# A change to a kernel

A Trainium2 kernel in Tile. Each change is traced through the code before it is run; then its result is given, and at the end why.

## The inputs

From the reference program:

~~~python
D_MODEL = 1024
BATCH = 1
SEQ = 256
DEPTH = 2
GRID_W = 64
CTX_LEN = 256
HEAD_DIM = 64
N_EVEN = (DEPTH + 1) // 2
N_ODD = DEPTH // 2
ROPE_THETA = 10000.0
EPS = 1e-6
ATTN_SCALE = HEAD_DIM ** -0.5
A_HEADS = 8
A_KV_HEADS = 2
A_WINDOW = 128
A_BLOCK = 128
B_HEADS = 8
B_WIN_H = 8
B_WIN_W = 16
C_HEADS = 8
C_KV_HEADS = 2
C_BLOCK = 128
D_CH = 512
HY_ORDER = 2
HY_SHORT = 3
HY_BANDS = 16
HY_EMB = 1 + 2 * HY_BANDS
HY_FFN = 64
HY_MAX_DECAY = math.log(1e-2) / 0.3
HY_MIN_DECAY = math.log(1e-2) / 1.5
A_Q = A_HEADS * HEAD_DIM
A_KV = A_KV_HEADS * HEAD_DIM
B_W = B_HEADS * HEAD_DIM
C_Q = C_HEADS * HEAD_DIM
C_KV = C_KV_HEADS * HEAD_DIM
EVEN_SPLIT = (A_Q, A_KV, A_KV, B_W, B_W, B_W)
ODD_SPLIT = (C_Q, C_KV, C_KV, 3 * D_CH)
EVEN_IN = A_Q + 2 * A_KV + 3 * B_W
ODD_IN = C_Q + 2 * C_KV + 3 * D_CH
EVEN_OUT = A_Q + B_W
ODD_OUT = C_Q + D_CH
N_EXPERTS = 16
N_GROUPS = 4
EXPERTS_PER_GROUP = N_EXPERTS // N_GROUPS
TOP_K = 2
D_EXPERT = 512
F32 = jnp.float32
~~~

The reference program's inputs, by name, type and shape:

~~~text
x: float32 [1, 256, 1024]
c: float32 [1, 1024]
ctx: float32 [1, 256, 1024]
c_ctx: float32 [1024]
w_ada: float32 [2, 1024, 6144]
b_ada: float32 [2, 6144]
norm_g: float32 [2, 2, 1024]
final_g: float32 [1024]
w_in_even: float32 [1, 1024, 2304]
w_out_even: float32 [1, 1024, 1024]
a_sink: float32 [1, 8]
b_rpb: float32 [1, 8, 15, 31]
w_in_odd: float32 [1, 1024, 2304]
w_out_odd: float32 [1, 1024, 1024]
c_qnorm: float32 [1, 64]
c_knorm: float32 [1, 64]
hy_short_w: float32 [1, 3, 1536]
hy_short_b: float32 [1, 1536]
hy_w1: float32 [1, 33, 64]
hy_b1: float32 [1, 64]
hy_f1: float32 [1, 64]
hy_w2: float32 [1, 64, 64]
hy_b2: float32 [1, 64]
hy_f2: float32 [1, 64]
hy_w3: float32 [1, 64, 2048]
hy_b3: float32 [1, 2048]
hy_bias: float32 [1, 2, 512]
w_router: float32 [1024, 16]
b_router: float32 [16]
moe_wg: float32 [2, 16, 1024, 512]
moe_wu: float32 [2, 16, 1024, 512]
moe_wd: float32 [2, 16, 512, 1024]
~~~

## The kernel

This version passes the check below. Parts that the changes do not touch are left out, as marked.

~~~python
import math
from contextlib import ExitStack
from itertools import chain
import numpy as np
import concourse.bass as bass
import concourse.tile as tile
from concourse import mybir
from concourse.bass import ds
from concourse.masks import make_identity
from concourse._compat import with_exitstack
F32 = mybir.dt.float32
F32R = mybir.dt.float32r
BF = mybir.dt.bfloat16
# ... lines 14 to 20 left out
P = 128
D = 1024
KD = 8
EPS = 1e-6
NEG = -1e30
NE = 16
RING, EXTRA = 7, 5
SLOTS = (96, 96)
# ... lines 29 to 33 left out
def _layout(parts):
    at, off = {}, 0
    for name, n in parts:
        at[name] = (off, n)
        off += n
    return at, off
CONST_AT, CONST_N = _layout([
    ("cos", 256), ("sin", 256), ("tri", 256), ("colm", 64), ("upper", 128),
    ("iota", 128), ("tok", 8), ("base", 16), ("rev", 16),
# ... lines 43 to 51 left out
def const_arrays():
# ... lines 53 to 79 left out
    put("iota", np.tile(q, (P, 1)))
# ... lines 81 to 113 left out
def prep(inp):
# ... lines 115 to 119 left out
    out["rows"] = np.concatenate([
# ... lines 121 to 135 left out
    aq = we[:, :512].reshape(D, 2, 4, 64).transpose(0, 2, 1, 3).reshape(D, 512)
# ... lines 137 to 139 left out
    ao = wo[:512].reshape(2, 4, 64, D).transpose(1, 0, 2, 3).reshape(512, D)
# ... lines 141 to 145 left out
    cq = wi[:, :512].reshape(D, 2, 4, 64).transpose(0, 2, 1, 3).reshape(D, 512)
    out["w_in_o"] = np.concatenate([wi[:, 768:1792], wi[:, 512:768], cq, wi[:, 1792:]], 1)
    wo = g["w_out_odd"][0]
    co = wo[:512].reshape(2, 4, 64, D).transpose(1, 0, 2, 3).reshape(512, D)
# ... lines 150 to 155 left out
    out["final_g"] = g["final_g"].reshape(1, D)
# ... lines 157 to 159 left out
    return {k: np.ascontiguousarray(v) for k, v in out.items()}
_INS = ["xin", "rows", "adab", "w_ada", "w_in_e", "w_out_e", "sinkb", "rpb", "w_in_o", "w_out_o", "hyw",
        "w_router", "final_g", "moe_wg", "moe_wu", "moe_wd", "consts", "hyc"]
class Stream:
    def __init__(self, nc, main, specs):
        self.nc, self.specs = nc, specs
        self.pools = {"main": main, "extra": None}
        self.held = {"main": [], "extra": []}
# ... lines 168 to 174 stand in the diff
            if self.pools[key] is None:
                return
            pool, bufs = self.pools[key]
            h = self.held[key]
# ... lines 179 to 185 stand in the diff
        self.ahead()
        t = self.tiles[self.used]
        self.used += 1
        return t
@with_exitstack
def tile_hybrid_flow(ctx, tc, xin, rows, adab, w_ada, w_in_e, w_out_e, sinkb, rpb, w_in_o, w_out_o, hyw,
                     w_router, final_g, moe_wg, moe_wu, moe_wd, consts, hyc, out, dbg=None, cap=128):
    nc = tc.nc
    V, S, G, T, SY = nc.vector, nc.scalar, nc.gpsimd, nc.tensor, nc.sync
    dbg = dbg or {}
    keep = ctx.enter_context(tc.tile_pool(name="keep", bufs=1))
    ring = ctx.enter_context(tc.tile_pool(name="ring", bufs=RING))
# ... lines 198 to 200 left out
    dram = ctx.enter_context(tc.tile_pool(name="dram", bufs=1, space=DRAM))
    def phase(kind):
# ... lines 203 to 206 left out
        bank["bufs"] = dict(acc=2, s=3, tp=2, y=1) if kind[0] == "p" else dict(acc=4, s=0, tp=2, y=2)
    def btile(shape, tag, name):
        return bank["pool"].tile(shape, F32, tag=tag, name=name, bufs=bank["bufs"][tag])
    def acc(name):
        return btile([P, 512], "acc", name)
    def stile(name):
        return btile([P, 512], "s", name)
    def tpt(name):
        return btile([P, 4, P], "tp", name)
# ... lines 216 to 218 left out
    mrow = dram.tile([2, 6, 2, D], F32, name="mrow")
    h2d = [dram.tile([512, D], F32, name="h2d0"), dram.tile([256, D], F32, name="h2d1")]
    caps = [min(cap, n) for n in SLOTS]
    over_tiles = [-(-(TT - c) // P) for TT, c in zip((512, 256), caps)]
    ybuf = [dram.tile([NE * n + 1, D], F32, name=f"ybuf{l}") for l, n in enumerate(SLOTS)]
    yover = [dram.tile([NE * n * P + 1, D], F32, name=f"yover{l}") for l, n in enumerate(over_tiles)]
    kspec = dram.tile([2, 2, 256, 512], F32, name="kspec")
    rows_sb = keep.tile([ROW_N, P], F32, name="rows_sb")
    SY.dma_start(rows_sb, rows)
    xr = keep.tile([P, 4, D], F32, name="xr")
    xv = xin.rearrange("(i p) d -> p i d", p=P)
    cst = keep.tile([P, CONST_N], F32, name="cst")
    def cc(name):
        o, n = CONST_AT[name]
        return cst[:, o : o + n]
    ident = keep.tile([P, P], F32, name="ident")
    make_identity(nc, ident)
# ... lines 236 to 241 left out
    wr = keep.tile([P, KD, NE], F32, name="wr")
# ... lines 243 to 254 left out
    def wtiles(ap, c0, c1, moe=False):
# ... lines 256 to 259 left out
        for k in range(0, v.shape[1], per):
            key = "main"
            if moe:
                key = "main" if nm[0] % (RING + EXTRA) < RING else "extra"
                nm[0] += 1
            r.append((v[:, k : k + per], [P, per, n], key))
        return r
    def ada_specs(l, parts, halves=(0, 1)):
        return sum([wtiles(w_ada[l], q * D + h * 512, q * D + h * 512 + 512) for q in parts for h in halves], [])
    def moe_specs(l):
        r = []
        for e in range(NE + 1):
            if e < NE:
                r += wtiles(moe_wg[l, e], 0, DE, True)
            if e:
                r += wtiles(moe_wd[l, e - 1], 0, D, True)
            if e < NE:
# ... lines 277 to 289 left out
    until_moe0 = len(specs)
# ... lines 291 to 295 left out
    W = Stream(nc, (ring, RING), specs)
    def first():
        ps0 = tpt("ps0")
        T.transpose(ps0[:, 0, 0:ROW_N], rows_sb, ident[:ROW_N, :ROW_N])
# ... lines 300 to 305 left out
    def ada_bias(l, part, pool):
        t = pool.tile([P, 4, P], F32, name=f"ab{l}_{part}", tag="ab", bufs=2)
        G.dma_start(t[:, 0:2], adab[l, part])
        if part in (1, 4):
            G.dma_start(t[:, 2:4], adab[l, 6 + part // 4])
        return t
    def g_ada(l, part, pool, cols=None, vs=(), halves=(0, 1), bias=None):
        t = bias if bias is not None else ada_bias(l, part, pool)
        for half in halves:
            ps = stile(f"ada{l}_{part}_{half}")
            for k in range(KD):
                if k % 4 == 0:
                    w = W.get()
# ... lines 319 to 325 left out
            if part in (1, 4):
                V.scalar_tensor_tensor(dst, dst, 1.0, t[:, 2 + half], op0=ALU.add, op1=ALU.mult)
            if cols is not None:
                yield
            if cols is not None:
                pt = tpt(f"adat{l}_{part}_{half}")
                T.transpose(pt[:, 0], dst, ident)
# ... lines 333 to 342 left out
        for _ in g:
# ... lines 344 to 350 left out
        for _ in side:
# ... lines 352 to 366 left out
        S.activation(rs, ss, AF.Sqrt, bias=epsc, scale=1.0 / D)
# ... lines 368 to 376 left out
        T.matmul(o, al, bh, start=first, stop=False)
        T.matmul(o, ah, bl, start=False, stop=False)
        T.matmul(o, ah, bh, start=False, stop=last)
# ... lines 380 to 400 left out
    class Splits:
        def __init__(self, tiles, n, lead=2, pool_lo=True):
# ... lines 403 to 415 left out
        def fill(self):
            while len(self.queue) <= self.lead:
                g = next(self.src, None)
                if g is None:
                    break
                self.queue.append(g)
# ... lines 422 to 424 left out
    def split_tiles(n, count):
        sp = Splits((W.get() for _ in range(count)), n, 0)
        for _ in range(4 * count):
# ... lines 428 to 478 left out
    def rope(dst, src, pool, nm, n=1):
# ... lines 480 to 487 left out
        G.tensor_tensor(dst, v3(t1), v3(sh), op=ALU.add)
    def g_attend(pool, chunks):
# ... lines 490 to 515 left out
        def weights(u):
# ... lines 517 to 531 left out
            for h in range(2):
                for j in range(n):
                    at = slice(j * w, j * w + w)
# ... lines 535 to 539 left out
        def scale(u):
# ... lines 541 to 546 left out
            for h in range(2):
                for j in range(n):
                    at = slice(j * w, j * w + w)
                    V.tensor_scalar_mul(pr[:, h, at], pr[:, h, at], ls[:, h, j : j + 1])
        def turn(u):
# ... lines 552 to 555 left out
            at = slice(u["qi"] * P, u["qi"] * P + P)
            for h in range(2):
                tp = tpt(f"tp{h}")
# ... lines 559 to 592 left out
    def g_out(l, pool, oh, ol, gate, tiles, ws, k0, lead=2):
        sp = ws if isinstance(ws, Splits) else Splits(ws, 512, lead, pool_lo=False)
# ... lines 595 to 609 left out
    def g_h2(l, i, ti, a, pool, g2, sh2, lg, parts=None):
        h2 = pool.tile([P, D], F32, name=f"h2_{l}_{i}", tag="h2", bufs=4 if l == 0 else 2)
        ss = small.tile([P, 1], F32, name=f"ssm{l}_{i}", tag="ss", bufs=4)
        S.activation(h2, xr[:, ti], AF.Square, accum_out=ss)
        rs = small.tile([P, 1], F32, name=f"rsm{l}_{i}", tag="rs", bufs=4)
        S.activation(rs, ss, AF.Sqrt, bias=epsc, scale=1.0 / D)
        yield
        V.reciprocal(rs, rs)
        V.scalar_tensor_tensor(h2, xr[:, ti], rs, g2[:, a], op0=ALU.mult, op1=ALU.mult)
        G.tensor_add(h2, h2, sh2[:, a])
        S.dma_start(h2d[l][i * P : (i + 1) * P, :], h2)
        yield
        hT = pool.tile([P, KD, P], F32, name=f"h2T_{l}_{i}", tag="h2T", bufs=2)
        for q in range(2):
            tp = tpt(f"h2p{l}_{i}_{q}")
            for k in range(4):
                T.transpose(tp[:, k], h2[:, (q * 4 + k) * P : (q * 4 + k + 1) * P], ident)
            S.activation(hT[:, 4 * q : 4 * q + 4], tp, AF.Copy)
        yield
        for k in range(KD):
            T.matmul(lg[:, i * NE : (i + 1) * NE], hT[:, k], wr[:, k], start=(k == 0), stop=(k == KD - 1))
        if parts:
            rest = pool.tile([P, D], F32, name=f"h2r{l}_{i}", tag="h2r")
            S.activation(parts[:, 0, i], h2, AF.Copy)
            V.tensor_sub(rest, h2, parts[:, 0, i])
            S.activation(parts[:, 1, i], rest, AF.Copy)
            G.tensor_sub(parts[:, 2, i], rest, parts[:, 1, i])
        yield
    def gather(l, dst, idx):
        G.indirect_dma_start(out=dst, out_offset=None, in_=h2d[l], in_offset=bass.IndirectOffsetOnAxis(ap=idx, axis=0),
                             bounds_check=h2d[l].shape[0] - 1, oob_is_err=False)
    def g_route(l, pool, lg, r):
        NT = 4 if l == 0 else 2
        TT = NT * P
        C = caps[l]
        n16 = NT * NE
# ... lines 646 to 648 left out
        def kt(name, shape=None, dt=F32, bufs=1):
            return pool.tile(shape or [P, n16], dt, name=f"{name}{l}", tag=name, bufs=bufs)
        rt = kt
# ... lines 652 to 654 left out
        V.tensor_add(i3(sel), i3(s), sb_bc[:, 8:24].unsqueeze(1).to_broadcast([P, NT, NE]))
        revb = cc("rev")[:, 0:4].unsqueeze(1).to_broadcast([P, NT * 4, 4])
        def first_max(val, mname, ohname):
# ... lines 658 to 660 left out
            V.tensor_tensor(v4(oh), v4(val), bc4(m), op=ALU.is_equal)
            V.tensor_tensor(v4(oh), v4(oh), revb, op=ALU.mult)
            r = rt("rmax", [P, NT * 4])
            V.reduce_max(r, v4(oh), axis=AX.X)
            V.tensor_tensor(v4(oh), v4(oh), bc4(r), op=ALU.is_equal)
            return m, oh
        m1, oh1 = first_max(sel, "m1", "oh1")
        sel2 = rt("sel2")
        V.scalar_tensor_tensor(sel2, oh1, NEG, sel, op0=ALU.mult, op1=ALU.add)
        m2, oh2 = first_max(sel2, "m2", "oh2")
        gs = rt("gs", [P, NT * 4])
        V.tensor_add(gs, m1, m2)
# ... lines 673 to 675 left out
        V.reduce_max(gm, g3(gs), axis=AX.X)
        go = rt("go", [P, NT * 4])
        V.tensor_tensor(g3(go), g3(gs), gb(gm), op=ALU.is_equal)
        V.tensor_tensor(g3(go), g3(go), cc("rev")[:, 0:4].unsqueeze(1).to_broadcast([P, NT, 4]), op=ALU.mult)
        V.reduce_max(gm, g3(go), axis=AX.X)
        V.tensor_tensor(g3(go), g3(go), gb(gm), op=ALU.is_equal)
        A = rt("A")
        V.tensor_add(A, oh1, oh2)
        V.tensor_tensor(v4(A), v4(A), bc4(go), op=ALU.mult)
# ... lines 685 to 687 left out
        pp = tpt(f"pos{l}")
        for i in range(NT):
            o = pp[:, 0, i * NE : (i + 1) * NE]
            for j in range(i):
                T.matmul(o, ones_b, Ab[:, j * NE : (j + 1) * NE], start=(j == 0), stop=False)
            T.matmul(o, upper_b, Ab[:, i * NE : (i + 1) * NE], start=(i == 0), stop=True)
        for i in range(NT):
            T.matmul(pp[:, 1, 0:NE], ones_b, Ab[:, i * NE : (i + 1) * NE], start=(i == 0), stop=(i == NT - 1))
        pos = rt("pos", [P, n16 + NE])
        posm = kt("posm")
        V.scalar_tensor_tensor(posm, pp[:, 0, 0:n16], 1.0, A, op0=ALU.add, op1=ALU.mult)
        V.tensor_scalar_add(posm, posm, -1.0)
        S.activation(pos[:, 0:n16], pp[:, 0, 0:n16], AF.Copy)
        S.activation(pos[:, n16:], pp[:, 1, 0:NE], AF.Copy)
# ... lines 702 to 704 left out
        V.reduce_sum(den, i3(comb), axis=AX.X)
        V.reciprocal(den, den)
        V.tensor_tensor(i3(comb), i3(comb), den.unsqueeze(2).to_broadcast([P, NT, NE]), op=ALU.mult)
        tab = kt("tab", [P, NT, NE, 6], BF)
        tb3 = tok_b.rearrange("p (i a) -> p i a", a=2)[:, 0:NT]
        for a in range(2):
            G.tensor_copy(tab[:, :, :, a], tb3[:, :, a : a + 1].to_broadcast([P, NT, NE]))
        G.tensor_copy(tab[:, :, :, 2:3], cc("one").unsqueeze(1).unsqueeze(2).to_broadcast([P, NT, NE, 1]))
        cb = kt("cb", dt=BF)
# ... lines 714 to 718 left out
        def one_hot(hp, pos_of, off, i, bufs):
            hot = hp.tile([P, P], BF, name=f"hot{l}", tag="hot", bufs=bufs)
            if off:
                hf = hp.tile([P, P], F32, name=f"hotf{l}", tag="hotf", bufs=1)
                V.tensor_scalar(hf, cc("iota"), float(off), pos_of(i), op0=ALU.add, op1=ALU.is_equal)
                V.tensor_copy(hot, hf)
            else:
                V.tensor_scalar(hot, cc("iota"), pos_of(i), None, op0=ALU.is_equal)
            return hot
        ids = kt("ids", [P, NE], I32)
        csl = kt("csl", [P, NE])
        def unpack(src, n, idst, cdst, hp):
            f = hp.tile([P, NE], F32, name=f"idf{l}", tag="idf", bufs=1)[:, 0:n]
            V.tensor_scalar(f, src[:, :, 2], -4096.0, 4096.0, op0=ALU.mult, op1=ALU.add)
            V.tensor_add(f, f, src[:, :, 0])
            V.tensor_add(f, f, src[:, :, 1])
            V.tensor_copy(idst, f)
            V.tensor_copy(f, src[:, :, 5])
            V.tensor_add(f, f, src[:, :, 4])
            V.tensor_add(cdst, f, src[:, :, 3])
        def group(es):
            idp = tpt(f"ids{l}_{es[0]}")
            for e in es:
                for i in range(NT):
                    hot = one_hot(pool, lambda i: posm[:, i * NE + e : i * NE + e + 1], 0, i, 4)
                    o = 6 * (e - es[0])
                    T.matmul(idp[:, 0, o : o + 6], hot, tab[:, i, e], start=(i == 0), stop=(i == NT - 1))
            n = len(es)
            at = slice(es[0], es[0] + n)
            unpack(idp[:, 0, 0 : 6 * n].rearrange("p (e a) -> p e a", a=6), n, ids[:, at], csl[:, at], pool)
        def rest():
            eb = kt("eb", [P, 2, NT])
            pq = kt("pq", [P, 2, NT])
            tmp = rt("rtmp")
            for a, oh in enumerate((oh1, oh2)):
                V.tensor_tensor(v4(oh), v4(oh), bc4(go), op=ALU.mult)
                V.tensor_mul(tmp, pos[:, 0:n16], oh)
                V.reduce_sum(pq[:, a], i3(tmp), axis=AX.X)
                V.tensor_tensor(i3(tmp), i3(oh), cc("base").unsqueeze(1).to_broadcast([P, NT, NE]), op=ALU.mult)
                V.reduce_sum(eb[:, a], i3(tmp), axis=AX.X)
            inm = kt("inm", [P, 2, NT])
            V.tensor_scalar(inm, pq, C - 0.5, None, op0=ALU.is_lt)
            ri = kt("ri", [P, 2, NT])
            rowi = keep.tile([P, 2 * NT], I32, name=f"rowi{l}")
# ... lines 763 to 768 stand in the diff
            cmi = kt("cmi", [P, 1], I32)
            V.tensor_copy(cmi, cmx)
            r.update(eb=eb, pq=pq, inm=inm, ri=ri, rowi=rowi, cmi=cmi)
        yield
        if l == 0:
# ... lines 774 to 794 stand in the diff
        C, N = caps[l], SLOTS[l]
        yb, yv = ybuf[l], yover[l]
        i3 = lambda t: t.rearrange("p (i e) -> p i e", i=NT)
        posm, tab, ids, csl, one_hot = (r[n] for n in ("posm", "tab", "ids", "csl", "one_hot"))
        lctx = tc.tile_pool(name=f"ml{l}", bufs=1, reuse_waits="tile")
        lp = lctx.__enter__()
        if l == 0:
            gts = [lp.tile([P, D], F32, name=f"gt{l}_{b}", tag=f"gt{b}") for b in range(2)]
            for t in gts:
                G.memset(t, 0.0)
            gather(l, gts[0][0:N], ids[0:N, 0:1])
        def halves(e):
            return [lp.tile([P, KD, N], F32R, name=f"{t}{l}_{e}", tag=t, bufs=2) for t in ("th", "tl")]
        def tokens(e):
            gt = gts[e % 2]
            if e + 1 < NE:
                gather(l, gts[(e + 1) % 2][0:N], ids[0:N, e + 1 : e + 2])
            yield
            th, tl = halves(e)
            new.append((th, tl))
            for q in range(2):
                if q:
                    yield
                tp = tpt(f"gp{l}_{e}_{q}")
                for k in range(4):
                    T.transpose(tp[:, k, 0:N], gt[0:N, (q * 4 + k) * P : (q * 4 + k + 1) * P], ident[0:N, 0:N])
                S.activation(th[:, q * 4 : q * 4 + 4], tp[:, :, 0:N], AF.Copy)
                V.tensor_sub(tl[:, q * 4 : q * 4 + 4], tp[:, :, 0:N], th[:, q * 4 : q * 4 + 4].bitcast(F32))
        def tokens_pe(e):
            hot = [one_hot(lp, lambda i: posm[:, i * NE + e : i * NE + e + 1], 0, i, 4) for i in range(NT)]
            idp = tpt(f"ids{l}_{e}")
            for i in range(NT):
                T.matmul(idp[:, 0, 0:6], hot[i], tab[:, i, e], start=(i == 0), stop=(i == NT - 1))
            V.reduce_sum(csl[:, e : e + 1], idp[:, 0, 3:6], axis=AX.X)
            yield
            th, tl = halves(e)
            new.append((th, tl))
            for q in range(2):
                if q:
                    yield
                tp = tpt(f"gp{l}_{e}_{q}")
                for k in range(4):
                    at = slice((q * 4 + k) * P, (q * 4 + k + 1) * P)
                    for j in range(3):
                        for i in range(NT):
                            T.matmul(tp[:, k, 0:N], parts[:, j, i, at], hot[i][:, 0:N], start=(j == 0 and i == 0), stop=(j == 2 and i == NT - 1))
                S.activation(th[:, q * 4 : q * 4 + 4], tp[:, :, 0:N], AF.Copy)
                V.tensor_sub(tl[:, q * 4 : q * 4 + 4], tp[:, :, 0:N], th[:, q * 4 : q * 4 + 4].bitcast(F32))
        def widen(th, tl, o, ahead=None, at=()):
            for k, hi, lo in split_tiles(512, 2):
                mm3(o[0:N], th[:, k], tl[:, k], hi, lo, k == 0, k == KD - 1)
                if ahead and k in at:
                    next(ahead, None)
        def inner(e, gu, out):
            he = lp.tile([P, DE], F32, name=f"he{l}_{e}", tag="he", bufs=1)
            S.activation(he[0:N], gu[0][0:N], AF.Silu)
            V.tensor_mul(he[0:N], he[0:N], gu[1][0:N])
            yield
# ... lines 853 to 860 stand in the diff
            yield
        def down(e, hh, hl, ahead, at):
            yp = [ypt(f"y{l}_{e}_{b}") for b in range(2)]
            for n, hi, lo in split_tiles(D, 2):
                k, b = n // 2, n % 2
# ... lines 866 to 881 stand in the diff
        run(take(0))
        prev = None
        for e in range(NE + 1):
            if l == 0 and e in (0, 3, 7, 11):
                r["group"](list(range(2, 6) if e == 0 else range(e + 3, min(e + 7, NE))))
            hid = []
            hidden = inner(e - 1, prev, hid) if e else iter(())
            ahead = take(e + 1) if e + 1 < NE else iter(())
            if e < NE:
                cur = new.pop()
# ... lines 892 to 903 stand in the diff
        W.ahead()
        over = nc.values_load(cmi[0:1, 0:1], min_val=0, max_val=TT)
        n_over = over_tiles[l]
        with tc.If(over > C):
            if l == 0:
                gt, ft = gts
            else:
                spare = m1.tile([P, 3, D], F32, name="spare", tag="h2parts")
                gt, ft = spare[:, 0], spare[:, 1]
            G.memset(gt, 0.0)
            with tc.For_i(0, NE, 1) as e:
                pe = lp.tile([P, NT, 1], F32, name=f"fpe{l}", tag="fpe", bufs=1)
                V.tensor_copy(pe, i3(posm)[:, :, ds(e, 1)])
                tab_e = lp.tile([P, NT, 6], tab.dtype, name=f"ftab{l}", tag="ftab", bufs=1)
                V.tensor_copy(tab_e.unsqueeze(2), tab[:, :, ds(e, 1), :])
                for sl in range(n_over):
                    fid = tpt(f"fid{l}_{sl}")
                    for i in range(NT):
                        hot = one_hot(lp, lambda i: pe[:, i], C + sl * P, i, 4)
                        T.matmul(fid[:, 0, 0:6], hot, tab_e[:, i], start=(i == 0), stop=(i == NT - 1))
                    fi = lp.tile([P, 1], I32, name=f"ffi{l}", tag="ffi", bufs=1)
                    fc = lp.tile([P, 1], F32, name=f"ffc{l}", tag="ffc", bufs=1)
                    r["unpack"](fid[:, 0, 0:6].rearrange("p (e a) -> p e a", a=6), 1, fi, fc, lp)
                    gather(l, gt, fi[:, :1])
                    th = ft.rearrange("p (k t) -> p k t", k=KD)
                    for q in range(2):
                        tp = tpt(f"fgp{l}_{q}")
                        for k in range(4):
                            T.transpose(tp[:, k], gt[:, (q * 4 + k) * P : (q * 4 + k + 1) * P], ident)
                        S.activation(th[:, q * 4 : q * 4 + 4], tp, AF.Copy)
                    gu = [acc(f"fgu{l}_{a}") for a in range(2)]
                    for a, ww in enumerate((moe_wg, moe_wu)):
                        for k in range(KD):
                            w = wsp.tile([P, DE], F32, name=f"fw{l}", tag="whi")
                            SY.dma_start(w, ww[l, ds(e, 1), k * P : (k + 1) * P, :].rearrange("a p n -> (a p) n"))
                            T.matmul(gu[a], th[:, k], w, start=(k == 0), stop=(k == KD - 1))
                    he = lp.tile([P, DE], F32, name=f"fhe{l}", tag="he", bufs=1)
                    S.activation(he, gu[0], AF.Silu)
                    V.tensor_mul(he, he, gu[1])
# ... lines 943 to 949 stand in the diff
                    for b in range(2):
                        for k in range(4):
                            w = wsp.tile([P, DE], F32, name=f"fwd{l}", tag="whi")
                            SY.dma_start(w, moe_wd[l, ds(e, 1), k * P : (k + 1) * P, b * 512 : b * 512 + 512].rearrange("a p n -> (a p) n"))
                            T.matmul(yp[b], hT[:, k], w, start=(k == 0), stop=(k == 3))
                        at = slice(b * 512, b * 512 + 512)
                        if l == 0:
                            V.tensor_scalar_mul(yo[:, at], yp[b], fc)
                        else:
                            V.scalar_tensor_tensor(yo[:, at], yp[b], fc, gate5[:, 0, at], op0=ALU.mult, op1=ALU.mult)
                    SY.dma_start(yv[ds(e * (n_over * P) + sl * P, P), :], yo)
            V.tensor_scalar(inm, inm, -1.0, 1.0, op0=ALU.mult, op1=ALU.add)
            V.tensor_scalar_add(pq, pq, -float(C) - NE * n_over * P)
            V.scalar_tensor_tensor(ri, eb, float(n_over * P), pq, op0=ALU.mult, op1=ALU.add)
            V.tensor_mul(ri, ri, inm)
# ... lines 965 to 971 stand in the diff
            SY.dma_start(dbg[name], t)
    def g_filters(pool, hc, hw):
        def hk(name):
            o, n = HY_AT[name]
            return hc[:, o - 1024 : o - 1024 + n]
        def sin_layer(dst, ps, f, b, nm):
            a = pool.tile([64, 256], F32, name="sa" + nm, tag="sa", bufs=1)
            q = pool.tile([64, 256], F32, name="sq" + nm, tag="sqq", bufs=1)
            V.tensor_scalar(a, ps, rcol(b)[0:64], rcol(f)[0:64], op0=ALU.add, op1=ALU.mult)
            V.tensor_scalar(q, a, 1.0 / (2 * math.pi), MAGIC, op0=ALU.mult, op1=ALU.add)
            V.tensor_scalar_add(q, q, -MAGIC)
            for c in TWO_PI:
                V.scalar_tensor_tensor(a, q, -c, a, op0=ALU.mult, op1=ALU.add)
# ... lines 985 to 1001 left out
        for o in range(2):
            fil, abt = [], []
            for i in range(2):
                ps = [(acc if i == 0 else stile)(f"hyf{o}{i}{d}") for d in range(2)]
# ... lines 1006 to 1014 left out
                fil.append(f)
                abt += ab
                if i:
                    for ab in abt[:3]:
                        G.tensor_add(abt[3], abt[3], ab)
                yield
            fils.append(fil)
            abts.append(abt)
        for o in range(2):
            fil = fils[o]
            G.memset(fil[0][1][0:1], 0.0)
# ... lines 1026 to 1032 left out
        for o in range(2):
            fil = fils[o]
            for ci, mat in enumerate(("fc", "fs")):
                m = hk(mat).rearrange("p (i f) -> p i f", i=2)
                for ft in range(2):
# ... lines 1038 to 1040 left out
                    kt = pool.tile([P, 512], F32, name=f"hykt{o}{ci}{ft}", tag="fk", bufs=2)
                    S.activation(kt, ps, AF.Copy)
                    G.dma_start(kspec[o, ci, ft * P : ft * P + P, :], kt)
                    yield
            nrm = tpt(f"hynorm{o}")
# ... lines 1046 to 1048 left out
            V.tensor_scalar(hn, nrm[:, 0, 0:4], EPS, 256.0, op0=ALU.add, op1=ALU.mult)
# ... lines 1050 to 1056 left out
    hh = ph.tile([P, KD, 512], F32R, name="hh0")
    hl = ph.tile([P, KD, 512], F32R, name="hl0")
    with tc.tile_pool(name="l0n", bufs=1, reuse_waits="tile") as pa:
        hw = pa.tile([65, 64 + 64 + 2048], F32, name="hyw_sb")
        hc = pa.tile([P, HY_N - 1024], F32, name="hyk")
        SY.dma_start(hw[:, 0:128], hyw[:, 0:128])
        SY.dma_start(hc[0:33, 0:256], hyc[0:33, 1024:1280])
        W.limit = 2
        W.ahead()
        SY.dma_start(hw[:, 128:], hyw[:, 128:])
        SY.dma_start(hc[:, 256:], hyc[:, 1280:])
        W.limit = 4
        W.ahead()
        for i in range(4):
            SY.dma_start(xr[:, i], xv[:, i])
        W.limit = RING
        W.ahead()
        SY.dma_start(cst, consts)
        SY.dma_start(wr, w_router.rearrange("(k p) e -> p k e", p=P))
        W.limit = len(specs)
        bias = {part: ada_bias(0, part, pa) for part in (1, 0)}
        first()
        def ada_half(part, half):
            run(g_ada(0, part, pa, cols=1 - part, halves=(half,), bias=bias[part]))
        filters = g_filters(pa, hc, hw)
        fill = lambda n=1: [next(filters, None) for _ in range(n)]
        fill(2)
        ada_half(1, 0)
        fill(3)
        S.activation(warm, epsc, AF.Sqrt)
        ada_half(0, 0)
        xn = [norm_row(0, i, pa) for i in range(4)]
        fill(2)
        for th in range(2):
            norm_cols(0, pa, xn, hh, hl, 0, th)
        fill()
        norm_cols(0, pa, xn, hh, hl, 1, 0)
        fill()
        norm_cols(0, pa, xn, hh, hl, 1, 1)
        fill()
        ada_half(1, 1)
        fill()
        ada_half(0, 1)
        fill()
        for kp in range(2, 4):
            for th in range(2):
                norm_cols(0, pa, xn, hh, hl, kp, th)
                fill()
        run(filters)
        V.tensor_copy(upper_b, cc("upper"))
        V.tensor_copy(tok_b, cc("tok"))
        V.tensor_copy(tri_b, cc("tri"))
        V.tensor_copy(ident_b, ident)
# ... lines 1110 to 1113 left out
    with tc.tile_pool(name="l0q", bufs=1, reuse_waits="tile") as pq:
# ... lines 1115 to 1123 left out
        def ev_rope(tile_of, nm):
            def f(c, ps):
                d = tile_of(c)
                S.activation(d[:, 0:256], ps[:, 0:256], AF.Copy)
                rope(d[:, 256:512].unsqueeze(1), ps[:, 256:512], pq, nm)
            return f
        def ev_copy(tile_of):
            def f(c, ps):
                S.activation(tile_of(c), ps, AF.Copy)
# ... lines 1133 to 1140 left out
        sp = Splits((W.get() for _ in range(9)), 256, pool_lo=False)
        for j in range(2):
            run(g_fm(sp, hh, hl, 0, ev_rope(lambda c: q_tile(2 * j + c), "q"), f"qa{j}"))
        run(g_kv(sp, hh, hl, ev_rope(lambda c: k_tile("a"), "k"), vA, "kva"))
        dense = []
        for j in range(2):
            dense += [g_fm(sp, hh, hl, 0, ev_copy(lambda c, j=j: q_tile(4 + 2 * j + c)), f"qb{j}"),
                      g_fm(sp, hh, hl, 0, ev_copy(lambda c, j=j: k_tile(2 * j + c)), f"kb{j}"),
                      g_tok(sp, hh, hl, vB[:, :, 256 * j : 256 * j + 256], f"vb{j}")]
# ... lines 1150 to 1157 left out
        def bias_load(c):
            E = tabs[c] = pe.tile([P, 2, 6, 64], F32, name=f"E{c}", tag="E", bufs=2)
            for rp in range(2):
                for h in range(2):
                    src = bass.AP(tensor=rpb.tensor, offset=rpb.offset + (2 * c + h) * 7 * 128 + (1 - rp) * 128 + 63,
                                  ap=[[wrow - 1, 64], [128, 6], [1, 64]])
                    G.dma_start(E[64 * rp : 64 * rp + 64, h], src)
        def bias_tab(c):
            Ef = tabs[c].rearrange("p h m k -> p (h m) k")
            V.scalar_tensor_tensor(Ef, Ef, 8.0, cc("colm").unsqueeze(1).to_broadcast([P, 12, 64]), op0=ALU.mult, op1=ALU.add)
# ... lines 1168 to 1170 left out
        def chunk_b(c):
            oh[4 + c], ol[4 + c] = htiles(pb, f"o{c}", 1, 512, f"oh{c}_") + htiles(pb, f"p{c}", 1, 512, f"ol{c}_")
            def bias(h, qt, ps):
                m0_ = 2 - 2 * (qt - 2)
                T.matmul(ps[:, 256:512], ident, tabs[c][:, h, m0_ : m0_ + 4, :].rearrange("p m k -> p (m k)"), start=False, stop=True)
            return dict(nm=f"B{c}", q=qs[4 + c], k=ks[c], v=lambda kc, h: vB[:, kc, 128 * c + 64 * h : 128 * c + 64 * h + 64],
                        oh=oh[4 + c], ol=ol[4 + c], bias=bias, sink=None, qtiles=(0, 1, 2, 3), prep=lambda: bias_tab(c))
        def ada_row(l, part):
            at = {1: 0, 0: 1}.get(part)
            return g_ada(l, part, pe, cols=at, vs=() if at is not None else ((0, 1) if l == 0 else (1,)))
        gate = {}
        def first_out():
            yield from g_out(0, pb, oh, ol, gate[0], [(i, i, i // 2) for i in range(4)], (W.get() for _ in range(2)), 0)
        second = Splits((W.get() for _ in range(2)), 512, pool_lo=False)
        def ahead_out():
            second.fill()
# ... lines 1187 to 1190 left out
        fill = chain(ada_row(0, 2), gate_rows(), ada_row(0, 4), ada_row(0, 3), first_out(),
                     ada_row(0, 5), ada_row(1, 1), ada_row(1, 0), ahead_out())
        weave(g_attend(pq, [chunk_b(c) for c in range(4)]), fill, 1.3)
# ... lines 1194 to 1198 left out
    oactx.__exit__(None, None, None)
    pectx.__exit__(None, None, None)
    m0ctx = tc.tile_pool(name="m0", bufs=1, reuse_waits="tile")
    m0 = m0ctx.__enter__()
    route0 = {}
    with tc.tile_pool(name="mp0", bufs=1, reuse_waits="tile") as pp_:
        g2 = bcast(0, 4, pp_, (0, 1))
        sh2 = bcast(0, 3, pp_, (0, 1))
        zr = pp_.tile([1, D], F32, name="zr")
        G.memset(zr, 0.0)
        for l in range(2):
            G.dma_start(ybuf[l][NE * SLOTS[l] : NE * SLOTS[l] + 1, :], zr)
            G.dma_start(yover[l][NE * over_tiles[l] * P : NE * over_tiles[l] * P + 1, :], zr)
        lg = ypt("lg0")
        ob = g_out(0, pb, oh, ol, gate[0], [(i, i, i // 2) for i in range(4)], second, 4)
        hs = [g_h2(0, i, i, i // 2, pp_, g2, sh2, lg) for i in range(4)]
        for _ in range(5):
            next(ob)
        S.activation(warm, epsc, AF.Sqrt)
        for i in range(4):
            next(ob, None)
            next(hs[i])
            if i:
# ... lines 1222 to 1226 left out
            if i < 3:
                next(hs[i + 1])
            next(hs[i])
    pbctx.__exit__(None, None, None)
    g5ctx = tc.tile_pool(name="g50", bufs=1, side="right", reuse_waits="tile")
    gate5 = bcast(0, 5, g5ctx.__enter__(), (0, 1))
    exctx = tc.tile_pool(name="extra0", bufs=EXTRA, side="right", reuse_waits="tile")
    W.extra((exctx.__enter__(), EXTRA))
# ... lines 1235 to 1241 stand in the diff
    exctx.__exit__(None, None, None)
    m0ctx.__exit__(None, None, None)
    phase("p1")
    hxctx = tc.tile_pool(name="l1h", bufs=1, reuse_waits="tile")
    ph = hxctx.__enter__()
    hh = ph.tile([P, KD, 512], F32R, name="hh1")
    hl = ph.tile([P, KD, 512], F32R, name="hl1")
    uctx = tc.tile_pool(name="l1u", bufs=1, reuse_waits="tile")
    uc = uctx.__enter__().tile([P, 12, 256], F32, name="uc")
    def ev_u(c0):
        def f(c, ps):
            cu = c0 + c
            w = lambda j: rcol("sw")[:, j * 12 + cu : j * 12 + cu + 1]
            S.activation(uc[:, cu], ps, AF.Identity, bias=rcol("sb")[:, cu : cu + 1], scale=w(1))
            V.scalar_tensor_tensor(uc[:, cu, 1:256], ps[:, 0:255], w(0), uc[:, cu, 1:256], op0=ALU.mult, op1=ALU.add)
            V.scalar_tensor_tensor(uc[:, cu, 0:255], ps[:, 1:256], w(2), uc[:, cu, 0:255], op0=ALU.mult, op1=ALU.add)
        return f
    order = tc.manual_schedule()
    order.__enter__()
    sp = Splits((W.get() for _ in range(9)), 256, pool_lo=False)
    with tc.tile_pool(name="l1n", bufs=1, side="right", reuse_waits="tile") as pa:
# ... lines 1263 to 1275 stand in the diff
        W.ahead()
        for i in (2, 3):
            xn[i] = norm_row(1, i, pa)
        for kp in range(4):
            norm_cols(1, pa, xn, hh, hl, kp, 1)
        def context():
            for i in (0, 1):
                combine(0, gate5, i, ys[i])
                yield
            for i in (0, 1):
                xn[i] = norm_row(1, i, pa)
                yield
            for kp in range(4):
                norm_cols(1, pa, xn, hh, hl, kp, 0)
                yield
        dense = chain(*[g_fm(sp, hh, hl, 256, ev_u(2 * j), f"uv{j}") for j in range(2)])
# ... lines 1292 to 1294 left out
    dump("x2", xr)
# ... lines 1296 to 1305 left out
    G.dma_start(hc, hyc[:, 0:1024])
    def g_qk(raw, gain, last, nm):
# ... lines 1308 to 1310 left out
        ms = tpt("ms" + nm)
        for i in range(4):
            T.matmul(ms[:, 0, 2 * i : 2 * i + 2], sq[:, i * P : i * P + P], cc("blk")[:, 0:P:64], start=True, stop=True)
# ... lines 1314 to 1318 left out
        G.tensor_copy(wide, rs.rearrange("p (i h) -> p i h", i=4).unsqueeze(3).to_broadcast([P, 4, 2, 64]))
        yield
        sc = tpt("sc" + nm)
        for i in range(4):
            T.matmul(sc[:, i], wide[:, i].rearrange("p h f -> p (h f)"), ident, start=True, stop=True)
        yield
        V.scalar_tensor_tensor(raw, raw, gain, sc.rearrange("p a b -> p (a b)"), op0=ALU.mult, op1=ALU.mult)
        last(raw)
        yield
    def ev_k(c, ps):
        raw = po.tile([P, 512], F32, name="rawk", tag="scr", bufs=2)
        S.activation(raw, ps, AF.Copy)
        def last(nn):
            S.activation(kC[:, 0:256], nn[:, 0:256], AF.Copy)
            rope(kC[:, 256:512].unsqueeze(1), nn[:, 256:512], pool, "k1")
        later.append(g_qk(raw, rcol("kn"), last, "k"))
    def ev_q(c0):
        got = []
        def f(c, ps):
            if c == 0:
                got.append(po.tile([P, 512], F32, name=f"rawq{c0}", tag="scr", bufs=2))
            S.activation(got[0][:, c * 256 : c * 256 + 256], ps, AF.Copy)
            if c == 1:
                later.append(g_qk(got[0], rcol("qn"), lambda nn: rope(qC[:, c0 : c0 + 2], nn, pool, "q1", 2), f"q{c0}"))
# ... lines 1343 to 1346 left out
    def hy_load(o):
        K = [[None] * 2, [None] * 2]
        for ci in range(2):
            for ft in range(2):
                K[ci][ft] = pool.tile([P, 512], F32, name=f"K{o}{ci}{ft}", tag="K", bufs=4)
                G.dma_start(K[ci][ft], kspec[o, ci, ft * P : ft * P + P, :])
        return K
    def g_hyf(o, K):
        zq = pool.tile([P, 2, 4, 256], F32, name=f"zt{o}", tag="pt").rearrange("p a b c -> p (a b c)")
        zt = [zq[:, i * 512 : i * 512 + 512] for i in range(2)]
        for i in range(2):
            tp = tpt(f"zp{o}{i}")
            for c in range(4):
                T.transpose(tp[:, c], uc[:, c, i * P : i * P + P], ident)
            S.activation(zt[i], tp.rearrange("p a b -> p (a b)"), AF.Copy)
        yield
        for ft in range(2):
            zs = [stile(f"Z{o}{ft}{ci}") for ci in range(2)]
            for ci, mat in enumerate(("dc", "ds")):
# ... lines 1366 to 1371 left out
            for ci in range(2):
                V.tensor_mul(K[ci][ft], zs[0], K[ci][ft])
                (G.tensor_add if ci else G.tensor_sub)(K[ci][ft], K[ci][ft], t[ci])
            yield
    def g_hyb(o, Y):
        for c in range(4):
            yp = tpt(f"yc{o}{c}").rearrange("p a b -> p (a b)")
            n = 0
            for ci, mat in enumerate(("dc", "ds")):
                for ft in range(2):
                    T.matmul(yp[:, 0:256], Y[ci][ft][:, c * P : c * P + P], hk(mat)[:, ft], start=(n == 0), stop=(n == 3))
                    n += 1
            j = o * 4 + c
            S.activation(uc[:, c], uc[:, c], AF.Copy, scale=rcol("hb")[:, j : j + 1])
            V.scalar_tensor_tensor(uc[:, c], yp[:, 0:256], hyn[:, j : j + 1], uc[:, c], op0=ALU.mult, op1=ALU.add)
            V.tensor_mul(uc[:, c], uc[:, c], uc[:, 4 * (o + 1) + c])
            if o == 1:
                S.activation(oh[4 + c], uc[:, c], AF.Copy)
                V.tensor_sub(ol[4 + c], uc[:, c], oh[4 + c].bitcast(F32))
            yield
    def chunk_c(c):
        return dict(nm=f"C{c}", q=qC[:, c], k=kC, v=lambda kc, h: vt1[:, kc, 64 * h : 64 * h + 64], oh=oh[c], ol=ol[c], bias=None,
                    sink=None, qtiles=(2, 3))
    K0 = hy_load(0)
    weave(g_hyf(0, K0), chain(*[g_fm(sp, hh, hl, 256, ev_u(4 + 2 * j), f"ug{j}") for j in range(2)]), 1.5)
# ... lines 1397 to 1402 left out
    weave(tail_side(), chain(g_kv(sp, hh, hl, ev_k, vt1, "kvc"), *[g_fm(sp, hh, hl, 256, ev_q(2 * j), f"qc{j}") for j in range(2)]), 1.0)
    class Part:
        def tile(self, shape, dt, name, tag, bufs):
            return po.tile(shape, dt, name=name, tag="scr", bufs=2)
    def second_half():
        yield from chain(*[g_fm(sp, hh, hl, 256, ev_u(8 + 2 * j), f"uh{j}") for j in range(2)])
        yield from g_ada(1, 2, Part(), vs=(1,))
# ... lines 1410 to 1424 left out
    m1ctx = tc.tile_pool(name="m1", bufs=1, reuse_waits="tile")
    m1 = m1ctx.__enter__()
# ... lines 1427 to 1429 left out
    fg = pb.tile([P, D], F32, name="fg")
    G.dma_start(fg, final_g[0].partition_broadcast(P))
# ... lines 1432 to 1434 left out
    ob = [g_out(1, pg, oh, ol, gate2, [(i, 2 + i, 0) for i in range(2)], (W.get() for _ in range(2)), k0) for k0 in (0, 4)]
# ... lines 1436 to 1438 left out
    route1 = {}
    parts = m1.tile([P, 3, 2, D], BF, name="h2parts", tag="h2parts")
    lg = ypt("lg1")
    hs = [g_h2(1, i, 2 + i, 0, pg, g2, sh2, lg, parts) for i in range(2)]
    for _ in range(3):
# ... lines 1444 to 1449 left out
    for _ in range(3):
        for i in range(2):
            next(hs[i])
    gate5 = bcast(1, 5, pb, (1,))
    run(g_route(1, m1, lg, route1))
    pgctx.__exit__(None, None, None)
    order.__exit__(None, None, None)
    l1ctx.__exit__(None, None, None)
    exctx = tc.tile_pool(name="extra1", bufs=EXTRA, side="right", reuse_waits="tile")
    W.extra((exctx.__enter__(), EXTRA))
    W.ahead()
    dump("x3", xr)
# ... lines 1462 to 1470 stand in the diff
            SY.dma_start(out[i * P : (i + 1) * P, :], xr[:, 2 + i])
    m1ctx.__exit__(None, None, None)
    pbctx.__exit__(None, None, None)
    exctx.__exit__(None, None, None)
    bank["ctx"].__exit__(None, None, None)
def _two_pi():
    c1 = np.float32(6.28125)
    c2 = np.float32(2 * math.pi - float(c1))
    c3 = np.float32(2 * math.pi - float(c1) - float(c2))
    return [float(c1), float(c2), float(c3)]
TWO_PI = _two_pi()
_OUTS = [((256, 1024), 'float32')]
def kernel(**inputs):
# ... lines 1484 to 1489 left out
    for name in _INS:
        a = host[name]
        arrays[f"in_{name}_dram"] = a
        args.append(nc.dram_tensor(f"in_{name}_dram", a.shape, mybir.dt.from_np(a.dtype), kind="ExternalInput").ap())
    for i, (shape, dtype) in enumerate(_OUTS):
        dt = mybir.dt.from_np(np.dtype(dtype))
        args.append(nc.dram_tensor(f"out_{i}_dram", shape, dt, kind="ExternalOutput").ap())
# ... lines 1497 to 1500 left out
~~~

## The check

Each version is built for the chip and then run in the instruction-level simulator with its race detector on. The run must end, and the outputs must be finite and agree with the reference within bounds. A version can fail by a data race, a semaphore race, a deadlock, NaN or inf, wrong values, a read of memory that it has not written, or a refusal by the build. The simulator fills memory that was never written with NaN and refuses most reads of bytes that still belong to an earlier tile. Tile gives a tile its slot at its first write; tiles of one tag take their slots in the order in which the code first writes them, while other ready work may be reordered; a deadlock over slots is found when the kernel is built.

## Change 1, to the kernel above

~~~diff
--- before.py
+++ after.py
@@ -168,7 +168,7 @@
         self.tiles, self.used, self.limit = [], 0, len(specs)
     def extra(self, pool):
         self.pools["extra"], self.held["extra"] = pool, []
-    def ahead(self):
+    def ahead(self, eng=None):
         while len(self.tiles) < self.limit:
             j = len(self.tiles)
             src, shape, key = self.specs[j]
@@ -179,7 +179,7 @@
             if len(h) >= bufs and h[-bufs] >= self.used:
                 return
             t = pool.tile(shape, F32, name="wt", tag="wt")
-            self.nc.sync.dma_start(t, src)
+            (eng or self.nc.sync).dma_start(t, src)
             self.tiles.append(t)
             h.append(j)
     def get(self):
@@ -763,6 +763,9 @@
             V.scalar_tensor_tensor(ri, eb, float(SLOTS[l]), pq, op0=ALU.mult, op1=ALU.add)
             V.tensor_scalar_add(ri, ri, -float(NE * SLOTS[l]))
             V.tensor_mul(ri, ri, inm)
+            early = kt("early", [P, 2, NT])
+            V.tensor_scalar(early, eb, NE - 1.5, None, op0=ALU.is_lt)
+            V.tensor_mul(ri[:, :, NT - 2 :], ri[:, :, NT - 2 :], early[:, :, NT - 2 :])
             V.tensor_scalar_add(rowi, ri.rearrange("p a i -> p (a i)"), float(NE * SLOTS[l]))
             cmx = rt("cmx", [P, 1])
             V.reduce_max(cmx, pos[:, n16:], axis=AX.X)
@@ -774,21 +777,18 @@
             group([0, 1])
         r.update(posm=posm, tab=tab, ids=ids, csl=csl, group=group, rest=rest, unpack=unpack, one_hot=one_hot, pos=pos)
         yield
-    def combine_get(l, qp, src, rows_, i, tags=("yg", "yh"), bufs=2):
+    def combine_get(l, ys, src, rows_, i):
         NT = 4 if l == 0 else 2
-        ys = []
-        for a, tg in enumerate(tags):
-            t = qp.tile([P, D], F32, name=f"{tg}c{l}_{i}", tag=tg, bufs=bufs)
+        for a, t in enumerate(ys):
             G.indirect_dma_start(out=t, out_offset=None, in_=src,
                                  in_offset=bass.IndirectOffsetOnAxis(ap=rows_[:, a * NT + i : a * NT + i + 1], axis=0))
-            ys.append(t)
         return ys
-    def combine(l, gate5, i, ys):
+    def combine(l, gate5, i, ys, eng=V):
         ix = i if l == 0 else 2 + i
-        V.tensor_add(ys[0], ys[0], ys[1])
+        eng.tensor_add(ys[0], ys[0], ys[1])
         if l == 0:
-            V.tensor_mul(ys[0], ys[0], gate5[:, i // 2])
-        V.tensor_add(xr[:, ix], xr[:, ix], ys[0])
+            eng.tensor_mul(ys[0], ys[0], gate5[:, i // 2])
+        eng.tensor_add(xr[:, ix], xr[:, ix], ys[0])
     def moe(l, r, gate5, parts=None):
         NT = 4 if l == 0 else 2
         TT = NT * P
@@ -853,8 +853,7 @@
             tp = tpt(f"hp{l}_{e}")
             for k in range(4):
                 T.transpose(tp[:, k, 0:N], he[0:N, k * P : (k + 1) * P], ident[0:N, 0:N])
-            hh = lp.tile([P, 4, P], F32R, name=f"hh{l}_{e}", tag="hh", bufs=2)[:, :, 0:N]
-            hl = lp.tile([P, 4, P], F32R, name=f"hl{l}_{e}", tag="hl", bufs=2)[:, :, 0:N]
+            hh, hl = (lp.tile([P, 4, N], F32R, name=f"{t}{l}_{e}", tag=t, bufs=2) for t in ("hh", "hl"))
             S.activation(hh, tp[:, :, 0:N], AF.Copy)
             V.tensor_sub(hl, tp[:, :, 0:N], hh.bitcast(F32))
             out += [hh, hl]
@@ -866,16 +865,55 @@
                 mm3(yp[b][0:N], hh[:, k], hl[:, k], hi, lo, k == 0, k == 3)
                 if ahead and n in at:
                     next(ahead, None)
-            yo = lp.tile([P, D], F32, name=f"yo{l}_{e}", tag="yo", bufs=2)
             ce = csl[0:N, e : e + 1]
+            last = e == NE - 1
+            if last:
+                others(yp, ce)
+            if l == 0 or not last:
+                yo = lp.tile([P, D], F32, name=f"yo{l}_{e}", tag="yo", bufs=2)
             if l == 0:
                 S.activation(yo[0:N, 0:512], yp[0][0:N], AF.Copy, scale=ce)
-                V.tensor_scalar_mul(yo[0:N, 512:1024], yp[1][0:N], ce)
+                if last:
+                    S.activation(yo[0:N, 512:1024], yp[1][0:N], AF.Copy, scale=ce)
+                else:
+                    V.tensor_scalar_mul(yo[0:N, 512:1024], yp[1][0:N], ce)
+            elif not last:
+                gated(yo, yp, ce)
+            if l == 0 or not last:
+                S.dma_start(yb[e * N : e * N + N, :], yo[0:N])
+        def gated(yo, yp, ce):
+            for b in range(2):
+                at = slice(b * 512, b * 512 + 512)
+                V.scalar_tensor_tensor(yo[0:N, at], yp[b][0:N], ce, gate5[0:N, 1 - l, at], op0=ALU.mult, op1=ALU.mult)
+        ex = {}
+        def others_slots():
+            t = lp.tile([P, 2, P], F32, name=f"hotT{l}", tag="hotT", bufs=1)
+            tp = tpt(f"hotp{l}")
+            for i in range(2):
+                hot = lp.tile([P, P], F32, name=f"hotx{l}_{i}", tag="hotx", bufs=1)
+                j = (NT - 2 + i) * NE + NE - 1
+                V.tensor_scalar(hot, cc("iota"), posm[:, j : j + 1], None, op0=ALU.is_equal)
+                T.transpose(tp[:, i], hot, ident)
+            S.activation(t, tp[:, 0:2], AF.Copy)
+            ex["hot"] = t
+        def others_rows():
+            if l == 0:
+                d = [lp.tile([P, D], F32, name=f"yr{t}", tag=t) for t in ("gt0", "gt1", "yi", "yj")]
             else:
-                for b in range(2):
-                    at = slice(b * 512, b * 512 + 512)
-                    V.scalar_tensor_tensor(yo[0:N, at], yp[b][0:N], ce, gate5[0:N, 0, at], op0=ALU.mult, op1=ALU.mult)
-            S.dma_start(yb[e * N : e * N + N, :], yo[0:N])
+                d = m1.tile([P, 3, D], F32, name="yr", tag="h2parts")
+                d = [d[:, 0], d[:, 1], d[:, 2], lp.tile([P, D], F32, name="yrj", tag="yj")]
+            ex["rows"] = [combine_get(l, d[2 * i : 2 * i + 2], yb, r["rowi"], NT - 2 + i) for i in range(2)]
+        def others(yp, ce):
+            for i, eng in enumerate((V, G)):
+                combine(l, gate5, NT - 2 + i, ex["rows"][i], eng)
+            yx = lp.tile([P, D], F32, name=f"yx{l}", tag="yo", bufs=2)
+            gated(yx, yp, ce)
+            for b in range(2):
+                at = slice(b * 512, b * 512 + 512)
+                for i in range(2):
+                    o = acc(f"last{l}_{b}{i}")
+                    T.matmul(o, ex["hot"][0:C, i], yx[0:C, at], start=True, stop=True)
+                    V.tensor_add(xr[:, 2 + i, at], xr[:, 2 + i, at], o)
         take = tokens if l == 0 else tokens_pe
         at = AT[l]
         new = []
@@ -892,12 +930,19 @@
                 gu = [acc(f"gu{l}_{e}_{a}") for a in range(2)]
                 widen(*cur, gu[0], chain(hidden, ahead), at[0])
             run(hidden)
+            if l == 0 and e == NE:
+                W.limit = until_moe0 + RING
+                W.ahead(S)
             if e:
                 down(e - 1, *hid, ahead, at[1])
             if e < NE:
                 widen(*cur, gu[1], ahead, at[2])
                 prev = gu
             run(ahead)
+            if e == NE - 2:
+                others_slots()
+            if e == NE - 1:
+                others_rows()
             if e == 1:
                 r["rest"]()
         eb, pq, inm, ri, cmi = (r[n] for n in ("eb", "pq", "inm", "ri", "cmi"))
@@ -943,7 +988,7 @@
                     tp = tpt(f"fhp{l}")
                     for k in range(4):
                         T.transpose(tp[:, k], he[:, k * P : (k + 1) * P], ident)
-                    hT = lp.tile([P, 4, P], F32, name=f"fhT{l}", tag="hh", bufs=2)
+                    hT = lp.tile([P, 4, P], F32, name=f"fhT{l}", tag="th", bufs=2)
                     S.activation(hT, tp, AF.Copy)
                     yp = [ypt(f"fy{l}_{b}") for b in range(2)]
                     yo = lp.tile([P, D], F32, name=f"fyo{l}", tag="yo", bufs=2)
@@ -965,7 +1010,7 @@
             rowo = lp.tile([P, 2 * NT], I32, name=f"rowo{l}", tag="rowo", bufs=1)
             V.tensor_scalar_add(rowo, ri.rearrange("p a i -> p (a i)"), float(NE * n_over * P))
             for i in range(NT):
-                combine(l, gate5, i, combine_get(l, lp, yv, rowo, i, ("yo", "yo")))
+                combine(l, gate5, i, combine_get(l, [lp.tile([P, D], F32, name=f"fy{l}_{i}{a}", tag="yo", bufs=2) for a in range(2)], yv, rowo, i))
         lctx.__exit__(None, None, None)
     def dump(name, t):
         if name in dbg:
@@ -1235,7 +1280,7 @@
     W.ahead()
     run(g_route(0, m0, lg, route0))
     order.__exit__(None, None, None)
-    W.limit = until_moe0 + 3
+    W.limit = until_moe0
     dump("x1", xr)
     phase("m0")
     moe(0, route0, gate5)
@@ -1263,13 +1308,8 @@
         xn = {}
         ys = {}
         def get(i):
-            ys[i] = combine_get(0, pa, ybuf[0], route0["rowi"], i)
+            ys[i] = combine_get(0, [pa.tile([P, D], F32, name=f"{t}{i}", tag=t, bufs=2) for t in ("yg", "yh")], ybuf[0], route0["rowi"], i)
         S.activation(warm, epsc, AF.Sqrt)
-        for i in (2, 3):
-            get(i)
-        sp.fill()
-        for i in (2, 3):
-            combine(0, gate5, i, ys[i])
         for i in (0, 1):
             get(i)
         W.limit = len(specs)
@@ -1462,9 +1502,7 @@
     phase("m1")
     moe(1, route1, gate5, parts)
     with tc.tile_pool(name="fin", bufs=1, reuse_waits="tile") as qp:
-        ys = [combine_get(1, qp, ybuf[1], route1["rowi"], i) for i in range(2)]
         for i in range(2):
-            combine(1, gate5, i, ys[i])
             junk = qp.tile([P, D], F32, name=f"junk{i}", tag="junk", bufs=2)
             rs = rstd(2 + i, junk, f"f{i}")
             V.scalar_tensor_tensor(xr[:, 2 + i], xr[:, 2 + i], rs, fg, op0=ALU.mult, op1=ALU.mult)
~~~

### Trace

1. Hunks in order.
 - `Stream.ahead(eng)`: the weight DMA may be issued from another queue; tag "wt" is unchanged.
 - `rest()`: new `early` [P,2,NT]; `ri` is masked for the last two token tiles before `rowi` is formed.
 - `combine_get` takes tiles; `combine` takes an engine.
 - `inner`: `hh`/`hl` become [P,4,N].
 - `down`: expert 15 goes through `others`; new `gated`.
 - New `others_slots` (tags hotT, hotx, one tp bank), `others_rows` (layer 0: lp tags gt0, gt1, yi, yj; layer 1: m1 tag h2parts and lp yj), `others` (tag yo, acc banks, `xr[:, 2:4]`).
 - Loop: `W.limit`/`W.ahead(S)` at e == 16, `others_slots` at 14, `others_rows` at 15.
 - `If` body: `hT` moves to tag "th", and its combine allocates on "yo".
 - Callers: `W.limit = until_moe0`; gets and combines for tiles 2 and 3 leave "l1n"; the final combines leave "fin".

2. Index mask. `ri` is formed as `eb*SLOTS + pq`, so `eb` is the expert number. `V.tensor_scalar(early, eb, NE - 1.5, ...)` gives 1 for experts 0 to 14 and 0 for 15. `ri` has already had 16*96 = 1536 subtracted, so a zero product becomes row 1536 after `V.tensor_scalar_add(rowi, ...)`. That is the zero row, written by `G.dma_start(ybuf[l][NE * SLOTS[l] : ...], zr)`. Could the overflow branch then lose expert 15? It rebuilds `ri` from `eb` and `pq`, so the mask does not reach it.

3. Values of the new path. `others_slots` makes `hot` [token, slot] and transposes it to [slot, token]; `T.matmul(o, ex["hot"][0:C, i], yx[0:C, at])` gives [128 tokens, 512]. C = N = 96, and `gated` writes `yx[0:N]`, so all 96 rows read are written. The gate index is `1 - l`: 1 for layer 0 (tiles 2, 3 use `i // 2` = 1) and 0 for layer 1. The target `xr[:, 2 + i]` is right in both layers. The arithmetic holds.

4. Engines. `combine(..., eng=G)` touches `ys`, `gate5` and `xr`, all in SBUF. The Trainium skill's PSUM page bars GpSimd from PSUM, and none of the three is there. The adds from `o` are on V, with one PSUM input. Legal.

5. DRAM order. `others_rows` gathers from `yb` after `down(14)` in the e = 15 trip, so rows of experts 0 to 14 are written earlier in program order, and `yb` is a tracked `dram.tile`. In layer 0 expert 15's store comes later and must wait for the gather. In layer 1 expert 15's rows are never stored, and step 2 shows that no index names them.

6. PSUM. During moe `acc` has 4 bufs. At e = 16 no `gu` is made; `inner(15)` reads the last pair, then `others` writes four `acc` tiles, each drained by one V add. `yp` uses y = 2. Nothing is held across.

7. Layer 1 slots. m1 tag "h2parts" holds `parts`, last read by `tokens_pe(15)`, run as `take(15)` during e = 14 and drained by `run(ahead)`. The tile `yr` follows, at 3*1024*4 = 12288 bytes against 3*2*1024*2 = 12288. Its last reader is `others` at e = 16. `spare` in the `If` comes third. These lifetimes do not cross.

8. Layer 0 slots. Pool lp has `bufs=1`, and `gts` is made with tags `gt0`, `gt1`. In the first trips e = 0, `gather(l, gts[1])` runs for expert 1 and `gts[0]` is transposed; in a middle trip the two swap; expert 15 uses `gts[1]`, transposed within the e = 14 trip. Then `others_rows` makes `lp.tile(..., tag=t) for t in ("gt0", "gt1", "yi", "yj")`. Each of the first two is a second tile of a one-slot tag. Are the old tiles finished at that point? In the `If` after the loop: `if l == 0:` / `gt, ft = gts`, then `G.memset(gt, 0.0)`, `gather(l, gt, fi[:, :1])`, `th = ft.rearrange(...)` and the activation that writes `th`. No printed line of the diff rebinds `gts`; `others_rows` binds only its local `d` and `ex["rows"]`. So the `If` still accesses the old tiles.

9. Does that close a cycle? A tile's release depends on all of its accessors, so the old `gt0` and `gt1` are released only after the `If`. The new tiles' first writes are the indirect gathers in `others_rows`; with one slot per tag, they wait for that release. In `others`, `combine(l, gate5, NT - 2 + i, ex["rows"][i], eng)` reads those rows and adds into `xr[:, 2]`. The `If` body contains `combine(l, gate5, i, ...)` for i = 0..3, which reads and writes `xr[:, 2]` and `xr[:, 3]` and follows in program order, so the `If`, scheduled as one unit, must follow `others`. The chain is: the gather waits for the old gt0's release, the release for the `If`, the `If` for `others`, and `others` for the gather. The branch need not be taken at run time, because the accesses are in the traced program. Reordering of ready work offers no way out, since every edge is a data or slot edge.

10. Could the order of first writes save it? The old tiles are first written by `G.memset(t, 0.0)` at the start of moe and the new ones at e = 15, so the old ones hold the slots. No second slot exists: the tile calls pass no `bufs`, and the pool has `bufs=1`.

11. Remaining places. `hT` [P,4,P] F32 is 2048 bytes under "th", whose slots are 8*96*4 = 3072 bytes with two bufs; the earlier `th` tiles end with their `widen` calls. In the `If`'s combine, two live "yo" tiles fit two bufs. `W.ahead(S)` at e = 16 stops when the ring tile is still unused (`h[-bufs] >= self.used`), and its DMA issue from ACT is HWDGE. The removed `sp.fill()` only changes when `Splits` fills. Space for yi, yj (4096 bytes each), hotT and hotx cannot be summed, because the other pools' lines are left out.

12. Weighing. Masking, matmul and gate values are sound, and layer 1's reuse is clean. The layer 0 reuse of gt0 and gt1 while `gts` is still used by the `If` forms a slot cycle on every schedule, before any value is computed. A space refusal is only possible. The forecast is a deadlock, found when the kernel is built.

Verdict before the run: it deadlocks (chance of passing: 6 in 100).

### Result

The version deadlocked.

~~~text
DeadlockException: Deadlock detected!
Tile yrgt0_7248 (needed by I-7254, InstDMACopy from kernel.py::783) is waiting for a slot of tag 'gt0' of pool 'ml0' (bufs=1); all of that tag's slots are held by gt0_0_3597.
Tile yrgt1_7249 (needed by I-7257, InstDMACopy from kernel.py::783) is waiting for a slot of tag 'gt1' of pool 'ml0' (bufs=1); all of that tag's slots are held by gt0_1_3598.
Tile wt_8123 (needed by I-8124, InstDMACopy from kernel.py::182) is waiting for a slot of tag 'wt' (without tag= or offset=, a tile's tag is its name) of pool 'ring' (bufs=7); all of that tag's slots are held by wt_7276, wt_7278, wt_7280, wt_7282, wt_7284, wt_7286, wt_7288.
If the tiles on a line above must be live at the same time, raise bufs= for their tag or give some of them another tag.
  line 1535, in kernel: with _tile.TileContext(nc) as tc:
~~~

## Trying a fix

Steps 8 to 10 found it: `yrgt0_7248` and `yrgt1_7249` wait for `gt0_0_3597` and `gt0_1_3598` in `ml0`, bufs=1. The ring line, `wt_8123` behind seven tiles, is taken as downstream. Repair: the `If` must use the row tiles, already on those slots and dead after `others`.

~~~diff
--- before.py
+++ after.py
@@ -952,5 +952,5 @@
         with tc.If(over > C):
             if l == 0:
-                gt, ft = gts
+                gt, ft = ex["rows"][0]
             else:
                 spare = m1.tile([P, 3, D], F32, name="spare", tag="h2parts")
~~~

The old tiles now end with expert 15's transposes, so the gathers get both slots. `ex["rows"][0]` holds two full [P, D] tiles, last read by the first `combine` in `others`, and the `If` clears its gather target first. No bytes are added. The risks are an unsummed space total with `yi`, `yj`, `hotT` and `hotx`, and a second cycle through the seven `wt` tiles, which should drain once layer 1 can run. A pass is more likely. Chance of passing: 77 in 100.

The patched version passed the check.

The run confirms that the slot cycle is gone; the `wt` line went with it, and the space fits. The patched version was not run on a chip, and no run shows whether the `If` is taken. The patch cures the fault and gives up nothing, since the `If` already followed `others`. "The old tiles now end with expert 15's transposes" holds for `gts[1]`; `gts[0]` ends with expert 14's. No printed place needs the same mending.

## Why change 1 failed

The deciding rule is that a tile gives up its slot only after all its accessors, with those in a conditional block counted whether or not the branch is taken. It comes from Tile's model, and the build's refusal agrees with it. Before the change the same `If` lines stood, but each tag had one tile, and layer 0's combine gathered tiles 2 and 3 into `yg` and `yh` of `l1n`, after `moe`.

On a chip. The build stops while the instructions are being ordered, so no program exists and nothing reaches a chip.

The trace in hindsight. Steps 8 to 10 decided it: 8 found the second tile on each one-slot tag and the later use of `gts`, 9 closed the cycle through `xr`, and 10 excluded rescue by the order of first writes. Those findings hold. Step 8 misplaced one trip: the gather of expert 1 into `gts[1]` and the transposes of `gts[0]` for expert 0 belong to `run(take(0))`, before the loop, while the trip e = 0 runs `take(1)`, which gathers expert 2 into `gts[0]` and transposes `gts[1]`. The cycle does not depend on this. The trace did not foresee the `wt` line, which was downstream: it went away with no edit to the prefetch.

Step 11 left the space sum open because pool lines are left out; the patched version keeps `yi`, `yj`, `hotT` and `hotx` and builds. Step 2 rested on the contents of `base`, which are not printed. The patched version leaves the masking to row 1536 as it was and its outputs agree with the reference, which supports that step without testing it alone.

To carry over. When a change allocates a tile on a tag whose slots are all taken by earlier tiles, as a second tile is with `bufs=1`, search for every later use of the tile whose slot it needs, conditional blocks included, and check whether such a use must come after the new tile's first write, directly or through other work.
